# A change to a kernel

A Trainium2 kernel in raw Bass for eight cores. Each change is traced through the code before it is run; then its result is given, and at the end why.

## The inputs

From the reference program:

~~~python
D_MODEL = 1024
BATCH = 1
SEQ = 512
DEPTH = 2
CHUNK = 64
EPS = 1e-6
N_A_LAYERS = DEPTH // 2
N_B_LAYERS = DEPTH - N_A_LAYERS
SSM_EXPAND = 2
D_INNER = SSM_EXPAND * D_MODEL
SSM_HEAD_DIM = 64
N_SSM_HEADS = D_INNER // SSM_HEAD_DIM
N_SSM_GROUPS = 8
HEADS_PER_GROUP = N_SSM_HEADS // N_SSM_GROUPS
D_STATE = 128
SSM_CONV = 4
D_CONV_CH = D_INNER + 2 * N_SSM_GROUPS * D_STATE
D_IN_PROJ = D_INNER + D_CONV_CH + N_SSM_HEADS
ATT_HEAD_DIM = 64
N_Q_HEADS = D_MODEL // ATT_HEAD_DIM
N_KV_HEADS = 4
Q_PER_KV = N_Q_HEADS // N_KV_HEADS
Q_DIM = N_Q_HEADS * ATT_HEAD_DIM
KV_DIM = N_KV_HEADS * ATT_HEAD_DIM
WINDOW = 128
WINDOW_CHUNKS = WINDOW // CHUNK
D_FF = 2816
FFN_CONV = 3
kernel_name = "yoco_mamba2_swa_sink_convffn"
~~~

The reference program's inputs, by name, type and shape, before any split over the cores:

~~~text
x: float32 [1, 512, 1024]
a_norm_pre: float32 [1, 1024]
a_in_proj: float32 [1, 1024, 6176]
a_conv_w: float32 [1, 4, 4096]
a_conv_b: float32 [1, 4096]
a_dt_bias: float32 [1, 32]
a_a_log: float32 [1, 32]
a_d_skip: float32 [1, 32]
a_gate_norm: float32 [1, 2048]
a_out_proj: float32 [1, 2048, 1024]
a_norm_post: float32 [1, 1024]
kv_norm: float32 [1024]
w_kv: float32 [1024, 512]
b_kv: float32 [512]
b_norm_pre: float32 [1, 1024]
w_q: float32 [1, 1024, 1024]
b_q: float32 [1, 1024]
sinks: float32 [1, 16]
w_o: float32 [1, 1024, 1024]
b_o: float32 [1, 1024]
b_norm_post: float32 [1, 1024]
f_norm_pre: float32 [2, 1024]
f_up: float32 [2, 1024, 5632]
f_conv_w: float32 [2, 3, 5632]
f_conv_b: float32 [2, 5632]
f_down: float32 [2, 2816, 1024]
f_norm_post: float32 [2, 1024]
~~~

## The kernel

This version passes the check below. Parts that the changes do not touch are left out, as marked.

~~~python
from contextlib import ExitStack
import numpy as np
import concourse.bass as bass
from concourse import mybir
from concourse.alu_op_type import AluOpType as ALU
F32, F32R = mybir.dt.float32, mybir.dt.float32r
ACT = mybir.ActivationFunctionType
AX_X = mybir.AxisListType.X
EXP_SET = "natural_log_exp_and_others"
P = 128
CORES = 8
DM, SEQ, EPS = 1024, 512, 1e-6
KT = DM // P
# ... lines 14 to 22 left out
HALVES = 4
DOWN_HALVES = 3
EARLY = 4
GATE0, GATES = 3, 17
OUT = CH
NQ = OUT + 2
PAD = P - NQ
NV = 3 * CH
NU = NV + 2
HALO = 4
NC_ = NU + HALO
W0, WC0, V0, Q0T = SEQ - NU, SEQ - NC_, SEQ - NV, SEQ - NQ
L2 = 3 * SC - W0
CS0 = 2 * SC - 1
NCS, CW = SEQ - CS0, W0 - CS0
OUT_K = DI // P
GROUP_SLABS = 6
N_IN = NG * GROUP_SLABS
OUT0 = N_IN
U0 = OUT0 + OUT_K
D0 = U0 + 2 * FT
KV0 = D0 + FT
Q_FIRST = 6
KS0 = KV0 + Q_FIRST
VS0 = KV0 + KT + 2
O0 = VS0 + 2
U1 = O0 + KT
D1 = U1 + 2 * FT
N_SLABS = D1 + FT
# ... lines 52 to 58 stand in the diff
HALF_BANKS = ((7, 4), (5, 6))
VALUE_BANKS = ((5, 6), (2, 3))
MIX_BANKS = (0, 1)
APART_BANKS = (0, 3)
QUERY_BANKS = (2, 5)
MORE0 = OUT0 + RING
FURTHER0 = KV0 + RING + MORE
PLACES, _order = [], list(range(RING))
for _n in range(N_SLABS):
    if _n == MORE0:
        _order = [RING + i for i in range(MORE)] + _order
    if _n == FURTHER0:
        _order = [RING + MORE + i for i in range(FURTHER)] + _order
    _place = _order.pop(0)
    _held = [m for m in range(_n) if PLACES[m][0] == _place]
    PLACES.append((_place, _held[-1] if _held else None, len(_held) + 1))
    _order.append(_place)
_cols, _n = {}, 0
for _name, _count in (("a_pre", KT), ("a_conv", 4 * 32), ("a_convb", 32), ("a_gate", OUT_K), ("a_post", KT),
                      ("kvn", KT), ("b_kv", 4), ("b_pre", KT), ("b_q", KT), ("b_o", KT), ("b_post", KT),
                      ("f_pre", 2 * KT), ("f_conv", 2 * 3 * 2 * FT), ("f_convb", 2 * 2 * FT), ("f_post", 2 * KT)):
    _cols[_name] = _n
    _n += _count
COL, N_COLS = _cols, _n
def split_order(n):
    return n // GROUP_SLABS * 3 + n % GROUP_SLABS if n < N_IN and n % GROUP_SLABS < 3 else None
def gate_split(n):
    p = (n - U0) // 2
    return p - GATE0 if U0 <= n < D0 and (n - U0) % 2 == 0 and GATE0 <= p < GATE0 + GATES else None
# ... lines 88 to 107 left out
def sp_program(k, sp):
    def slab(n):
        place, before, _ = PLACES[n]
        if before is not None and split_order(before) is not None:
            sp.wait_ge(*k.lo_ready(before))
        elif before is not None and gate_split(before) is not None:
            sp.wait_ge(k.dlo_done, gate_split(before) + 1)
        elif before is not None and D0 <= before < KV0:
            sp.wait_ge(k.dlo_done, GATES + before - D0 + 1)
        elif before is not None:
            sp.wait_ge(k.slab_used, before + 1)
        elif n == MORE0:
            sp.wait_ge(k.slab_used, N_IN)
        elif n == FURTHER0:
            sp.wait_ge(k.slab_used, KV0)
        sp.dma_start(k.raw[place], k.d_slabs[n * P:(n + 1) * P, :]).then_inc(k.raw_loaded[place], 16)
# ... lines 124 to 129 left out
    slab(0)
    x_tiles(1, 2)
    slab(1)
    x_tiles(3, 4)
    slab(2)
# ... lines 135 to 141 left out
    for n in range(3, U0):
        slab(n)
    sp.dma_start(k.nsink[:, :], k.d_sinks.to_broadcast([NQ, 16])).then_inc(k.late_loaded, 16)
    sp.dma_start(k.amask[:, :], k.d_amask).then_inc(k.late_loaded, 16)
    sp.dma_start(k.colmask[:, :], k.d_colmask.to_broadcast([P, NQ])).then_inc(k.late_loaded, 16)
    sp.dma_start(k.rows[:, :], k.d_rows.to_broadcast([OUT, DM])).then_inc(k.late_loaded, 16)
    for n in range(U0, N_SLABS):
        slab(n)
    for half in range(2):
        sp.wait_ge(k.final_done, half + 1)
        t = slice(half * 512, (half + 1) * 512)
        sp.dma_start(k.d_out[:, t], k.down[:, half, :]).then_inc(k.stored, 16)
    sp.wait_ge(k.stored, 32)
def pool_program(k, pool):
    pool.memset(k.ones[:, :], 1.0).then_inc(k.ones_set, 1)
    pool.wait_ge(k.ones_set, 1)
    pool.affine_select(out=k.ident[:, :], in_=k.ones[:, :], compare_op=ALU.is_equal, fill=0.0,
                       base=0, pattern=[[1, P]], channel_multiplier=-1).then_inc(k.consts_ready, 1)
    pool.affine_select(out=k.tri[:, :], in_=k.ones[:, :], compare_op=ALU.is_ge, fill=0.0,
                       base=0, pattern=[[1, P]], channel_multiplier=-1).then_inc(k.consts_ready, 1)
    def add_squares(t, width):
        for c in range(1, KT):
            pool.wait_ge(k.bsq_done, 16 * t + KT + c + 1)
            if c > 1:
                pool.wait_ge(k.bsq_added, t * (KT - 1) + c - 1)
            before = k.stream_sums[:, 0:width] if c > 1 else k.sqs[:, 0, 0:width]
            pool.tensor_tensor(k.stream_sums[:, 0:width], before, k.sqs[:, c, 0:width], ALU.add).then_inc(k.bsq_added, 1)
    pool.wait_ge(k.slab_used, U0)
    pool.memset(k.o2[:, :, NQ:P], 0.0).then_inc(k.padded, 1)
    pool.memset(k.hs1[:, :, NQ:P], 0.0).then_inc(k.padded, 1)
    add_squares(0, NU)
# ... lines 173 to 179 stand in the diff
def low_slab(k, eng, n):
    i = split_order(n)
    eng.wait_ge(k.hi_act, i + 1)
    eng.tensor_tensor(k.wlo[i % HALVES][:, :], k.raw[PLACES[n][0]], k.whi[i % HALVES][:, :], ALU.subtract).then_inc(k.lo_ready(n)[0], 1)
def pe_program(k, pe):
    ps = k.ps
    def parts(n, c, w=P):
        s = split_order(n) % HALVES
        return k.whi[s][:, c * w:(c + 1) * w], k.wlo[s][:, c * w:(c + 1) * w]
    def full(n, c, bank):
        wh, wl = parts(n, c)
        pe.matmul(ps[:, bank, :], wh, k.hs[:, c, 0, :], start=(c == 0), stop=False)
        pe.matmul(ps[:, bank, :], wh, k.hs[:, c, 1, :], start=False, stop=False)
        return pe.matmul(ps[:, bank, :], wl, k.hs[:, c, 0, :], start=False, stop=(c == KT - 1))
    def window(n, c, bank):
        if n < GROUP_SLABS and n % GROUP_SLABS == 3:
            pe.wait_ge(k.window_done, c + 1)
        src = k.hw[:, c, :] if n % GROUP_SLABS == 3 else k.hw[:, c, HALO:]
        return pe.matmul(ps[:, bank, 0:src.shape[1]], weights(n, c), src, start=(c == 0), stop=(c == KT - 1))
    def slab_ready(n):
        if split_order(n) is not None:
            pe.wait_ge(*k.lo_ready(n))
        else:
            place, _, held = PLACES[n]
            pe.wait_ge(k.raw_loaded[place], 16 * held)
    def weights(n, c, w=P):
        return k.raw[PLACES[n][0]][:, c * w:(c + 1) * w]
    def slab(n, bank, block, between=None):
        slab_ready(n)
        for c in range(KT):
            last = block(n, c, bank)
            if between and c == KT // 2 - 1:
                between()
        last.then_inc(k.slab_used, 1)
    def first_slabs(jobs, parts_done, base, also=None, skew=0, lead=0):
        for step in range(KT + lead + skew * (len(jobs) - 1)):
            if step < KT:
                pe.wait_ge(parts_done, base + step + 1)
            if also:
                also(step)
            for j, (n, bank, block) in enumerate(jobs):
                c = step - lead - skew * j
                if not 0 <= c < KT:
                    continue
                if c == 0:
                    slab_ready(n)
                last = block(n, c, bank)
                if c == KT - 1:
                    last.then_inc(k.slab_used, 1)
    pe.wait_ge(k.ones_set, 1)
    pe.wait_ge(k.consts_ready, 2)
    def keep_clock(n, bank=7, at=0):
        for _ in range(n):
            last = pe.matmul(ps[:, bank, at:at + P], k.ones[:, :], k.ones[:, :], start=True, stop=True)
# ... lines 234 to 279 left out
    def ssd_5(g):
        pe.wait_ge(k.gsq_added, g + 1)
        pe.matmul(ps[:, 3, 0:NU], k.ones[:, :], k.gsq[0][:, :], start=True, stop=True).then_inc(k.gate_sums_ready, 1)
# ... lines 283 to 290 left out
    def in_proj_group(G):
        g = G - 1
        for j in range(GROUP_SLABS if G < NG else 2):
            n = G * GROUP_SLABS - 2 + j
            if n < GROUP_SLABS:
                slab(n, FIRST_BANKS[n], window)
# ... lines 297 to 306 left out
            slab(n, j % 3, window if j in (0, 1, 5) else full, first_turns if late and j == 3 else None)
# ... lines 308 to 316 left out
    def with_first_slabs(step):
# ... lines 318 to 324 left out
        if step == 0:
            keep_clock(WARM[5])
        if step == KT - 1:
            last.then_inc(k.dt_ready, 1)
        if step == SUM_STEP:
            pe.wait_ge(k.sq_added, KT)
            pe.matmul(ps[:, 6, :], k.ones[:, :], k.acc[:, :], start=True, stop=True).then_inc(k.sums_ready, 1)
    keep_clock(WARM[0])
    first_slabs([(j, FIRST_BANKS[j], full) for j in range(3)], k.lo_part_done, 0, with_first_slabs, 2, 1)
    slab(3, FIRST_BANKS[3], window)
# ... lines 335 to 340 left out
    def slab_rows(n, src, width):
        slab_ready(n)
        for m in range(KT):
            last = pe.matmul(ps[:, m, 0:width], weights(n, m), src, start=False, stop=False)
        last.then_inc(k.slab_used, 1)
    def tail_rows(n, srcs, width):
        for j in range(2):
            slab_ready(n + j)
        for m in range(KT):
            for j in range(2):
                last = pe.matmul(ps[:, m, 0:width], weights(n + j, m), srcs[j], start=False, stop=(j == 1))
                if m == KT - 1 and j == 0:
                    last.then_inc(k.slab_used, 1)
            last.then_inc(k.mix_ready if m < KT - 1 else k.slab_used, 1)
    pe.wait_ge(k.xbc_scaled, 4 * NG)
    for kk in range(EARLY):
        slab_ready(OUT0 + kk)
        pe.wait_ge(k.yn_done, kk + 1)
        out_part(kk, 2)
    keep_clock(WARM[3], 4)
    ssd_2(NG - 1)
    pe.wait_ge(k.z_scaled, 2 * NG)
    for kk in range(EARLY):
        out_part(kk, 0, 1)
        if kk == EARLY - 2:
            ssd_3(NG - 1)
            ssd_4(NG - 1)
    pe.wait_ge(k.y_done, 2 * NG - 1)
    for kk in range(EARLY):
        out_part(kk, 5, 7)
    ssd_5(NG - 1)
    pe.wait_ge(k.y_done, 2 * NG)
    for kk in range(EARLY):
        out_part(kk, 4, 6)
    pe.wait_ge(k.gate_copied, NG)
    for kk in range(EARLY):
        out_part(kk, 3).then_inc(k.slab_used, 1)
    for kk in range(EARLY, OUT_K - 2):
        pe.wait_ge(k.yn_done, kk + 1)
        slab_rows(OUT0 + kk, k.yn[:, kk, :], NU)
# ... lines 381 to 388 stand in the diff
    post_squares(0, NU)
    keep_clock(WARM[1], 7, 256).then_inc(k.warmed, 1)
    up = lambda n, c, bank: pe.matmul(ps[:, bank, 0:NU], weights(n, c), k.hs0[:, c, :], start=(c == 0), stop=(c == KT - 1))
    first_slabs([(U0 + j, j, up) for j in range(4)], k.part_done, 0, lambda step: step == KT and pre_squares(0, NU), 1)
    def gate_halves(p, bank):
        s = gate_split(U0 + 2 * p)
        if s == 0:
            pe.wait_ge(k.h0s_done, 8)
        pe.wait_ge(k.dlo_done, s + 1)
        for c in range(KT):
            wh, wl = (w[s % DOWN_HALVES][:, c * P:(c + 1) * P] for w in (k.dhi, k.dlo))
            both, high = k.h0s[:, c, :, :].rearrange("p s t -> p (s t)"), k.h0s[:, c, 0, :]
            end = c == KT - 1
            if not end:
                pe.matmul(ps[:, bank, 0:2 * NU], wh, both, start=(c == 0), stop=False)
            pe.matmul(ps[:, bank, 0:NU], wl, high, start=False, stop=False)
            if end:
                pe.matmul(ps[:, bank, 0:2 * NU], wh, both, start=False, stop=True).then_inc(k.slab_used, 1)
    for p in range(2, FT):
        if p >= 3:
            pe.wait_ge(k.u_done, p - 2)
        bank = 2 * (p % 3)
        if gate_split(U0 + 2 * p) is None:
            slab(U0 + 2 * p, bank, up)
        else:
            gate_halves(p, bank)
        slab(U0 + 2 * p + 1, bank + 1, up)
    last_up = [2 * (p % 3) + v for p in range(FT - 3, FT) for v in range(2)]
    def down_block(kk, m, start, stop):
        wh, wl = (w[(GATES + kk) % DOWN_HALVES][:, m * P:(m + 1) * P] for w in (k.dhi, k.dlo))
        pe.matmul(ps[:, m, 0:2 * NV], wh, k.f0[:, kk, :, :].rearrange("p s t -> p (s t)"), start=start, stop=False)
        return pe.matmul(ps[:, m, 0:NV], wl, k.f0[:, kk, 0, :], start=False, stop=stop)
    for kk in range(FT - 2):
        pe.wait_ge(k.f_lo_done, kk + 1)
        pe.wait_ge(k.dlo_done, GATES + kk + 1)
        for m in range(KT) if kk else (6, 7, *last_up):
            if kk == 0 and m in last_up[::2]:
                pe.wait_ge(k.u_done, FT - 2 + last_up.index(m) // 2)
            last = down_block(kk, m, kk == 0, False)
        last.then_inc(k.slab_used, 1)
    pe.wait_ge(k.f_lo_done, FT)
    pe.wait_ge(k.dlo_done, GATES + FT)
    for m in range(KT):
        last = down_block(FT - 2, m, False, False)
        if m == KT - 1:
            last.then_inc(k.slab_used, 1)
        down_block(FT - 1, m, False, True).then_inc(k.mix_ready if m < KT - 1 else k.slab_used, 1)
    kv = lambda n, c, bank: pe.matmul(ps[:, bank, 0:NV], weights(n, c), k.hk[:, c, :], start=(c == 0), stop=(c == KT - 1))
    def query_slab(t):
        n = KV0 + t if t < Q_FIRST else KV0 + t + 2
        slab_ready(n)
        for c in range(KT):
            if t == 0:
                pe.wait_ge(k.q_part_done, c + 1)
            last = pe.matmul(ps[:, QUERY_BANKS[t // 4] + t % 4 // 2, t % 2 * 2 * NQ:(t % 2 + 1) * 2 * NQ], weights(n, c), k.apart[:, c, :],
                             start=(c == 0), stop=(c == KT - 1))
        last.then_inc(k.slab_used, 1)
    pe.wait_ge(k.down_added, QUERY_BANKS[0] + 2)
    pe.wait_ge(k.q_h_done, KT)
    query_slab(0)
# ... lines 449 to 456 stand in the diff
        pe.wait_ge(k.kv_done, kt + 1)
        if u == 1:
            pe.wait_ge(k.kv_scaled, 2)
        if u >= 2:
            pe.wait_ge(k.masked, u - 1)
        if u == 3:
            pe.wait_ge(k.vtok_done, 1)
        for t in range(4):
            last = pe.matmul(ps[0:NQ, SCORE_BANKS[u][t // 2], (t % 2) * NV:(t % 2 + 1) * NV], k.qz[:, kt * 4 + t, h, :], k.kp[:, kt, :],
                             start=True, stop=True)
        last.then_inc(k.scores_ready, 1)
    def v_tokens():
        pe.wait_ge(k.masked, 2)
        pe.wait_ge(k.kv_done, 4)
        for kt in range(2):
            pe.transpose(ps[:, 4, kt * P:(kt + 1) * P], k.vp[:, kt, 0:P], k.ident[:, :])
            last = pe.transpose(ps[0:CH, 4, (2 + kt) * P:(3 + kt) * P], k.vp[:, kt, P:NV], k.ident[:, :])
        last.then_inc(k.vtok_ready, 1)
    def values(u):
        kt, h = u // 2, u % 2
        a, b = VALUE_BANKS[u % 2]
        pe.wait_ge(k.probs_done, u + 1)
        if u == 0:
            pe.wait_ge(k.qz_done, 4)
        if u == 1:
            pe.wait_ge(k.kv_scaled, 4)
        if u >= 2:
            pe.wait_ge(k.pta_done, u - 1)
            pe.wait_ge(k.ptb_done[0], u - 1)
        for t in range(4):
            c = slice(t * NQ, (t + 1) * NQ)
            pe.transpose(ps[:, a, c], k.probs[u][:, t, 0:P], k.ident[0:NQ, 0:NQ])
            last = pe.transpose(ps[0:CH, b, c], k.probs[u][:, t, P:NV], k.ident[0:NQ, 0:NQ])
        last.then_inc(k.pt_ready, 1)
    def mix_values(u):
        kt, h = u // 2, u % 2
        pe.wait_ge(k.pta_done, u + 1)
        pe.wait_ge(k.ptb_done[kt], h + 1)
        if h == 0:
            pe.wait_ge(k.masked, 3 + kt)
        r = slice(64 * h, 64 * h + 64)
        pe.matmul(ps[r, MIX_BANKS[kt], 0:4 * NQ], k.vtok[:, kt, r], k.pta[u % 2][:, :, :], start=True, stop=False)
        pe.matmul(ps[r, MIX_BANKS[kt], 0:4 * NQ], k.vtok[0:CH, 2 + kt, r], k.ptb[u % 2][:, :, :], start=False, stop=True).then_inc(k.o_ready, 1)
    def o_ready(kt):
        pe.wait_ge(k.o_done, kt + 1)
        if kt == 0:
            pe.wait_ge(k.masked, 4)
            pe.wait_ge(k.padded, 2)
        for j in range(4):
            slab_ready(O0 + 4 * kt + j)
    def o_columns(kt, *ms):
        for m in ms:
            for j in range(4):
                kk = 4 * kt + j
                last = pe.matmul(ps[:, HALF_BANKS[kt][m // 4], (m % 4) * P:(m % 4 + 1) * P], weights(O0 + kk, m), k.o2[:, kk, :],
                                 start=(j == 0), stop=(j == 3))
                if m == KT - 1:
                    last.then_inc(k.slab_used, 1)
# ... lines 515 to 524 stand in the diff
    v_tokens()
    values(0)
    values(1)
    scores(3)
    mix_values(0)
    mix_values(1)
    keep_clock(WARM[4], 3)
    o_ready(0)
    o_columns(0, 0, 1, 2, 3, 4, 5)
    values(2)
    values(3)
    o_columns(0, 6)
    mix_values(2)
    mix_values(3)
    o_columns(0, 7)
    o_ready(1)
    o_columns(1, *range(KT))
    def sum_squares(done, half, bank):
        pe.wait_ge(done, half + 1)
        for c in range(4 * half, 4 * half + 4):
            last = pe.matmul(ps[:, bank, 0:NQ], k.ones[:, :], k.sqs[:, c, 0:NQ], start=(c == 0), stop=(c == KT - 1))
        if half:
            last.then_inc(k.sq1_summed, 1)
    def up1_apart(i, cs):
        n = U1 + i
        slab_ready(n)
        for c in cs:
            if c % 4 == 0:
                pe.wait_ge(k.apart_done, c // 4 + 1)
            last = pe.matmul(ps[:, APART_BANKS[i % 2], i // 2 * 2 * NQ:(i // 2 + 1) * 2 * NQ], weights(n, c), k.apart[:, c, :],
                             start=(c == 0), stop=(c == KT - 1))
        if c == KT - 1:
            last.then_inc(k.slab_used, 1)
# ... lines 558 to 568 left out
    for ct in range(1, CT1):
        if ct >= 3:
            pe.wait_ge(k.u1_done, ct - 2)
        for i in range(4):
# ... lines 573 to 576 left out
            last.then_inc(k.slab_used, 1)
    def down_pair(p, ct):
        for e in range(2):
            last = pe.matmul(ps[OUT * e:OUT * e + OUT, 4 + ct, :], k.f1[:, 2 * p + e, :], weights(D1 + 2 * p + e, ct, 512),
                             start=(p == 0), stop=(p == FT // 2 - 1))
            if ct:
                last.then_inc(k.slab_used, 1)
# ... lines 584 to 603 left out
def act_program(k, act):
    ps = k.ps
    own = Steps(act, k.act_own)
    def high(G, j):
        n, i = G * GROUP_SLABS + j, 3 * G + j
        if i >= HALVES:
            act.wait_ge(k.slab_used, (i - HALVES) // 3 * GROUP_SLABS + (i - HALVES) % 3 + 1)
        place, _, held = PLACES[n]
        act.wait_ge(k.raw_loaded[place], 16 * held)
        act.activation(k.whi[i % HALVES][:, :], k.raw[place], ACT.Copy).then_inc(k.hi_act, 1)
# ... lines 614 to 624 left out
    for c in range(KT):
        act.wait_ge(k.x_loaded[c], 16)
        act.activation(k.hs[:, c, 0, :], k.h[:, c, :], ACT.Copy, scale=col(k, "a_pre", c)).then_inc(k.hi_part_done, 1)
        if c == 0:
            act.wait_ge(k.wdt_loaded, 16)
            act.activation(k.wdt_hi[:, :], k.wdt[:, :], ACT.Copy).then_inc(k.wdt_hi_done, 1)
# ... lines 631 to 670 left out
    def conv_silu(G, i):
# ... lines 672 to 676 left out
        act.activation(dst, k.cacc[1][:, 0:NU] if i == 3 else k.cacc[i % 2][:, :], ACT.Silu).then_inc(k.xbc_done, 1)
# ... lines 678 to 699 left out
    def b_tokens(g):
# ... lines 701 to 703 left out
        act.activation(k.btok[:, :, :], ps[:, 7, 0:3 * SC].rearrange("p (c n) -> p c n", c=3), ACT.Copy).then_inc(k.btok_done, 1)
    def gate_copy(g):
# ... lines 706 to 708 left out
        act.activation(k.grstd[:, :], ps[:, 3, 0:NU], ACT.Copy).then_inc(k.gate_copied, 1)
# ... lines 710 to 718 left out
    def in_group(G):
# ... lines 720 to 726 left out
        for j in range(2):
            act.wait_ge(k.z_scaled, g * 2 + j + 1)
            act.activation(k.sz[:, j, :], k.sz[:, j, :], ACT.Silu).then_inc(k.z_done, 1)
# ... lines 730 to 769 left out
    high(1, 2)
    for G in range(1, NG + 1):
        in_group(G)
    y_squares(NG - 1)
    gate_copy(NG - 1)
    gate_rstd(NG - 1)
    def mix_squares(t, end, width):
        def square(m, src):
            act.activation(k.sqs[:, m, 0:width], src[:, m, 0:width], ACT.Square).then_inc(k.bsq_done, 1)
        def added_square(m):
            act.wait_ge(k.down_added, m + 1)
            square(m, k.mix)
        for m in range(KT):
            if m < KT - 1:
                act.wait_ge(k.mix_ready, (KT - 1) * t + m + 1)
            else:
                act.wait_ge(k.slab_used, end)
            if t == 0:
                square(m, ps)
                continue
            act.activation(k.mix[:, m, 0:width], ps[:, m, width:2 * width], ACT.Copy).then_inc(k.low_copied, 1)
            if m:
                added_square(m - 1)
        if t:
            added_square(KT - 1)
        act.wait_ge(k.sq_summed, 2 * t + 1)
        rsqrt(k.rpost[:, 0:width], ps[:, 0, SUMS_AT[t]:SUMS_AT[t] + width]).then_inc(k.rstd_done, 1)
    def next_parts(t, name, off, dst, h0, width):
        for c in range(KT):
# ... lines 799 to 804 stand in the diff
    next_parts(0, "f_pre", 0, k.hs0, W0, NU)
    def high_half(i, n):
        place, _, held = PLACES[n]
        act.wait_ge(k.raw_loaded[place], 16 * held)
        act.activation(k.dhi[i % DOWN_HALVES][:, :], k.raw[place], ACT.Copy).then_inc(k.dhi_done, 1)
    def gate_high(p):
        if p - GATE0 >= DOWN_HALVES:
            act.wait_ge(k.slab_used, U0 + 2 * (p - DOWN_HALVES) + 1)
        high_half(p - GATE0, U0 + 2 * p)
    def down_high(kk):
        if kk >= DOWN_HALVES:
            act.wait_ge(k.slab_used, D0 + kk - DOWN_HALVES + 1)
# ... lines 817 to 832 stand in the diff
        for v in range(2):
# ... lines 834 to 845 stand in the diff
    for kk in range(DOWN_HALVES, FT):
        down_high(kk)
        if kk < DOWN_HALVES + KT:
            c = kk - DOWN_HALVES
            act.activation(k.apart[:, c, 0:NQ], k.h[:, c, Q0T:SEQ], ACT.Copy, scale=col(k, "b_pre", c)).then_inc(k.q_h_done, 1)
    act.preload_act_table_set(EXP_SET)
    mix_squares(1, KV0, NV)
    next_parts(1, "kvn", 0, k.hk, V0, NV)
    def kv_bias(i):
        act.wait_ge(k.kv_scaled, i + 1)
        dst = (k.kp if i < 2 else k.vp)[:, i % 2, :]
        act.activation(dst, k.kvs[i % 2][:, :], ACT.Identity, bias=col(k, "b_kv", i)).then_inc(k.kv_done, 1)
    def v_tokens():
        act.wait_ge(k.vtok_ready, 1)
        act.activation(k.vtok[:, 0:2, :], ps[:, 4, 0:2 * P].rearrange("p (k d) -> p k d", k=2), ACT.Copy)
        act.activation(k.vtok[0:CH, 2:4, :], ps[0:CH, 4, 2 * P:4 * P].rearrange("p (k d) -> p k d", k=2), ACT.Copy).then_inc(k.vtok_done, 1)
    def exp_scores(u):
        act.wait_ge(k.nmax_done, u + 1)
        for i in range(4):
            act.activation(k.probs[u][:, i, :], k.probs[u][:, i, :], ACT.Exp, bias=k.nmax[u][:, i:i + 1],
                           scale=CH ** -0.5, accum_out=k.psum_[u][:, i:i + 1])
        act.activation(k.esink[u][:, :], k.dsink[u][:, :], ACT.Exp).then_inc(k.exp_done, 1)
    def probs_by_keys(u):
        act.wait_ge(k.pt_ready, u + 1)
        if u < 2:
            act.activation(k.ptb[u][:, :, :].rearrange("p i q -> p (i q)"), ps[0:CH, VALUE_BANKS[u][1], 0:4 * NQ], ACT.Copy).then_inc(k.ptb_done[0], 1)
        if u >= 2:
            act.wait_ge(k.o_ready, u - 1)
        act.activation(k.pta[u % 2][:, :, :].rearrange("p i q -> p (i q)"), ps[:, VALUE_BANKS[u % 2][0], 0:4 * NQ], ACT.Copy).then_inc(k.pta_done, 1)
    def o_copy(kt):
        act.wait_ge(k.o_ready, 2 * kt + 2)
        act.activation(k.o2[:, kt * 4:kt * 4 + 4, 0:NQ], ps[:, MIX_BANKS[kt], 0:4 * NQ].rearrange("p (i q) -> p i q", i=4), ACT.Copy).then_inc(k.o_done, 1)
# ... lines 878 to 892 left out
    for half in range(2):
        act.wait_ge(k.mixt_done, half + 1)
        act.activation(k.sqs[:, 4 * half:4 * half + 4, 0:NQ], k.mixt[:, 4 * half:4 * half + 4, :], ACT.Square).then_inc(k.osq_done, 1)
    act.wait_ge(k.sq1_summed, 1)
    rsqrt(k.rpost1[:, :], ps[:, 7, 0:NQ]).then_inc(k.rcol_done, 1)
    for half in range(2):
        act.wait_ge(k.h1_done, half + 1)
        act.activation(k.sqs[:, 4 * half:4 * half + 4, 0:NQ], k.h1[:, 4 * half:4 * half + 4, :], ACT.Square).then_inc(k.h1sq_done, 1)
    act.wait_ge(k.sq1_summed, 2)
    rsqrt(k.rpre1[:, :], ps[:, 4, 0:NQ]).then_inc(k.rcol_done, 1)
    for ct in range(CT1):
# ... lines 904 to 913 left out
        act.activation(k.cv1[q][:, 0:2, :], k.cv1[q][:, 0:2, :], ACT.Silu).then_inc(k.f1silu_done, 1)
    act.preload_act_table_set(EXP_SET)
    def low_half(half):
        if half == 0:
            act.wait_ge(k.down_ready, 1)
        else:
            act.wait_ge(k.slab_used, N_SLABS)
        act.activation(k.lowd[:, half, :], ps[OUT:2 * OUT, 4 + half, :], ACT.Copy).then_inc(k.lowd_done, 1)
# ... lines 922 to 930 left out
def dve_program(k, dve):
    ps = k.ps
# ... lines 933 to 942 left out
    for c in range(KT):
        dve.wait_ge(k.hi_part_done, c + 1)
        dve.scalar_tensor_tensor(out=k.hs[:, c, 1, :], in0=k.h[:, c, :], scalar=col(k, "a_pre", c), in1=k.hs[:, c, 0, :],
                                 op0=ALU.mult, op1=ALU.subtract).then_inc(k.lo_part_done, 1)
        if c == 0:
            dve.wait_ge(k.wdt_hi_done, 1)
            dve.tensor_tensor(k.wdt_lo[:, :], k.wdt[:, :], k.wdt_hi[:, :], ALU.subtract).then_inc(k.wdt_lo_done, 1)
# ... lines 950 to 962 left out
    def scale_xbc(G, i):
        dve.wait_ge(k.slab_used, G * GROUP_SLABS + i + 1)
# ... lines 965 to 987 left out
    def scale_z(g, j):
        dve.wait_ge(k.slab_used, g * GROUP_SLABS + GROUP_SLABS - 1 + j)
# ... lines 990 to 996 left out
    def dt_steps():
# ... lines 998 to 1006 left out
        own.link(dve.tensor_tensor(k.dte[:, :], k.dte[:, :], k.dta[:, :], ALU.subtract))
    def decay_steps():
# ... lines 1009 to 1014 left out
        dve.tensor_tensor_scan(out=k.cs[:, :], data0=k.ones[:, :], data1=k.dta[:, :], initial=0.0,
# ... lines 1016 to 1123 left out
            scale_xbc(G, 3)
            low(G + 1, 2)
            conv(G, 3)
    dve.wait_ge(k.small_loaded, 16 * 4)
    scale_xbc(0, 0)
    dt_steps()
    scale_xbc(0, 1)
    decay_steps()
    conv(0, 1)
    dt_columns()
    scale_xbc(0, 2)
    scale_xbc(0, 3)
    conv(0, 2)
    conv(0, 3)
    for G in range(1, NG + 1):
        in_group(G)
    add_gate_squares(NG - 1)
    norm_y(NG - 1)
    def boundary(t, w_post, off, h0, width):
        dve.wait_ge(k.rstd_done, 2 + 2 * t)
        def scaled(c):
            if c == KT - 1 and t == 0:
                dve.wait_ge(k.warmed, 1)
            src = k.mix[:, c, 0:width] if t else ps[:, c, 0:width]
            own.done(dve.scalar_tensor_tensor(out=k.mix[:, c, 0:width], in0=src, scalar=col(k, w_post, off + c),
                                              in1=k.rpost[:, 0:width], op0=ALU.mult, op1=ALU.mult))
        scaled(0)
        for c in range(KT):
            own.wait()
# ... lines 1153 to 1165 stand in the diff
        dve.wait_ge(k.fsilu_done, p + 1)
        dve.wait_ge(k.fconv_done, 2 * p + 2)
        dve.tensor_tensor(k.cv[q][:, 0, :], k.cv[q][:, 0, :], k.cv[q][:, 1, :], ALU.mult).then_inc(k.f_prod_done, 1)
    def f_low(p):
        dve.wait_ge(k.f_hi_done, p + 1)
        dve.tensor_tensor(k.f0[:, p, 1, :], k.cv[p % 2][:, 0, :], k.f0[:, p, 0, :], ALU.subtract).then_inc(k.f_lo_done, 1)
    def low_half(i, n):
        dve.wait_ge(k.dhi_done, i + 1)
        dve.tensor_tensor(k.dlo[i % DOWN_HALVES][:, :], k.raw[PLACES[n][0]], k.dhi[i % DOWN_HALVES][:, :],
                          ALU.subtract).then_inc(k.dlo_done, 1)
    def down_low(kk):
        low_half(GATES + kk, D0 + kk)
    for p in range(FT):
        q, b = p % 2, 2 * (p % 3)
        if gate_split(U0 + 2 * p) is None:
            dve.wait_ge(k.slab_used, U0 + 2 * p + 2)
            dve.tensor_tensor(k.u[q][:, :, :], ps[:, b:b + 2, 0:NU], mid(k.rpre[:, 0:NU], 2), ALU.mult).then_inc(k.u_done, 1)
        else:
            dve.wait_ge(k.ulow_done, gate_split(U0 + 2 * p) + 1)
            own.link(dve.tensor_tensor(k.ulow[q][:, :], ps[:, b, 0:NU], k.ulow[q][:, :], ALU.add))
            dve.tensor_tensor(k.u[q][:, 0, :], k.ulow[q][:, :], k.rpre[:, 0:NU], ALU.mult)
            dve.wait_ge(k.slab_used, U0 + 2 * p + 2)
            dve.tensor_tensor(k.u[q][:, 1, :], ps[:, b + 1, 0:NU], k.rpre[:, 0:NU], ALU.mult).then_inc(k.u_done, 1)
        if p:
            f_product(p - 1)
        if gate_split(U0 + 2 * (p + 2)) is not None:
            low_half(p + 2 - GATE0, U0 + 2 * (p + 2))
        dve.wait_ge(k.u_done, p + 1)
        for s in (1, 2):
            for v in range(2):
                if s == 1:
                    dve.wait_ge(k.ftap0_done, 2 * p + v + 1)
                else:
                    dve.wait_ge(k.dve_own, own.n - 1 + v)
                w = col(k, "f_conv", (2 - s) * 2 * FT + p + v * FT)
                ins = dve.scalar_tensor_tensor(out=k.cv[q][:, v, :], in0=k.u[q][:, v, 2 - s:NU - s], scalar=w, in1=k.cv[q][:, v, :],
                                               op0=ALU.mult, op1=ALU.add)
                if s == 1:
                    own.done(ins)
                else:
# ... lines 1206 to 1215 stand in the diff
    f_low(FT - 1)
    for kk in range(DOWN_HALVES, FT):
        down_low(kk)
    dve.wait_ge(k.late_loaded, 16 * 4)
    own.link(dve.tensor_scalar(k.nsink[:, :], k.nsink[:, :], -1.0, None, ALU.mult))
    own.link(dve.tensor_tensor(k.wq[:, :], k.par[:, COL["f_post"]:COL["f_post"] + KT], k.par[:, COL["b_pre"]:COL["b_pre"] + KT], ALU.mult))
    dve.memset(k.qz[:, :, :, :], 0.0).then_inc(k.qz_zeroed, 1)
    for m in range(KT):
        dve.wait_ge(k.low_copied, m + 1)
        dve.tensor_tensor(k.mix[:, m, 0:NV], ps[:, m, 0:NV], k.mix[:, m, 0:NV], ALU.add).then_inc(k.down_added, 1)
        dve.wait_ge(k.down_added, m + 1)
        dve.tensor_scalar(k.apart[:, m, NQ:2 * NQ], k.mix[:, m, NV - NQ:NV], k.wq[:, m:m + 1], None, ALU.mult).then_inc(k.q_part_done, 1)
    boundary(1, "f_post", 0, V0, NV)
    dve.wait_ge(k.rstd_done, 5)
    def kv_scale(i):
        if i < 2:
            dve.wait_ge(k.slab_used, KS0 + i + 1)
        else:
            dve.wait_ge(k.slab_used, VS0 + i - 1)
            dve.wait_ge(k.kv_done, i - 1)
        dve.tensor_tensor(k.kvs[i % 2][:, :], ps[:, (0, 1, 2, 3)[i], 0:NV], k.rpre[:, 0:NV], ALU.mult).then_inc(k.kv_scaled, 1)
    def queries(kt):
        dve.wait_ge(k.slab_used, KV0 + (4, KT + 2)[kt])
        if kt:
            dve.wait_ge(k.qz_done, 2)
        bank = QUERY_BANKS[kt]
        src = ps[:, bank:bank + 2, 0:4 * NQ].rearrange("p b (i q) -> p b i q", i=2)
        for dst, at, r in ((k.qs, 0, k.rpre[:, NV - NQ:NV]), (k.qs2, NQ, k.rqboth[:, :])):
            for j in range(2):
                own.done(dve.tensor_tensor(dst[:, 2 * j:2 * j + 2, :], src[:, j, :, at:at + NQ], mid(r, 2), ALU.mult))
        own.wait()
        own.link(dve.tensor_tensor(k.qs[:, :, :], k.qs[:, :, :], k.qs2[:, :, :], ALU.add))
        b = k.par[:, COL["b_q"] + 4 * kt:COL["b_q"] + 4 * kt + 4].rearrange("p (i o) -> p i o", o=1)
        for h in range(2):
            r = slice(64 * h, 64 * h + 64)
            dve.tensor_tensor(k.qz[r, 4 * kt:4 * kt + 4, h, :], k.qs[r, :, :], b[r, :, :].to_broadcast([64, 4, NQ]), ALU.add).then_inc(k.qz_done, 1)
    def masked_max(u):
        dve.wait_ge(k.scores_ready, u + 1)
        kt, h = u // 2, u % 2
        for i, bank in enumerate(SCORE_BANKS[u]):
            own.done(dve.tensor_tensor(k.probs[u][:, 2 * i:2 * i + 2, :], ps[0:NQ, bank, 0:2 * NV].rearrange("p (i t) -> p i t", i=2),
                                       mid(k.amask[:, :], 2), ALU.add))
        own.wait()
        dve.tensor_reduce(out=k.rmax[u][:, :], in_=k.probs[u][:, :, :], axis=AX_X, op=ALU.max).then_inc(k.masked, 1)
        dve.wait_ge(k.masked, u + 1)
        sink = k.nsink[:, kt * 8 + h * 4:kt * 8 + h * 4 + 4]
        own.link(dve.scalar_tensor_tensor(out=k.nmax[u][:, :], in0=k.rmax[u][:, :], scalar=-(CH ** -0.5), in1=sink, op0=ALU.mult, op1=ALU.min))
        dve.tensor_tensor(k.dsink[u][:, :], k.nmax[u][:, :], sink, ALU.subtract).then_inc(k.nmax_done, 1)
    def normalise(u):
        dve.wait_ge(k.exp_done, u + 1)
        own.link(dve.tensor_tensor(k.den[u][:, :], k.psum_[u][:, :], k.esink[u][:, :], ALU.add))
        own.link(dve.reciprocal(k.den[u][:, :], k.den[u][:, :]))
        w = k.den[u][:, :].rearrange("p (i o) -> p i o", o=1).to_broadcast([NQ, 4, NV])
        dve.tensor_tensor(k.probs[u][:, :, :], k.probs[u][:, :, :], w, ALU.mult).then_inc(k.probs_done, 1)
    def probs_by_keys(u):
        dve.wait_ge(k.pt_ready, u + 1)
        dve.wait_ge(k.o_ready, u - 1)
        dve.tensor_copy(k.ptb[u % 2][:, :, :].rearrange("p i q -> p (i q)"), ps[0:CH, VALUE_BANKS[u % 2][1], 0:4 * NQ]).then_inc(k.ptb_done[1], 1)
    def by_tile(name, off, half):
        i = COL[name] + off + 4 * half
# ... lines 1276 to 1291 stand in the diff
    normalise(3)
    probs_by_keys(2)
    probs_by_keys(3)
    halves = [slice(0, 4), slice(4, 8)]
    def o_half(kt, half):
        return ps[:, HALF_BANKS[kt][half], :].rearrange("p (i q) -> p i q", i=4)[:, :, 0:NQ]
    own.done(dve.tensor_tensor(k.bf[:, :], k.par[:, COL["b_post"]:COL["b_post"] + KT], k.par[:, COL["f_pre"] + KT:COL["f_pre"] + 2 * KT], ALU.mult))
    for half, t in enumerate(halves):
        own.done(dve.tensor_tensor(k.apart[:, t, 0:NQ], k.h[:, t, Q0T:SEQ], by_tile("f_pre", KT, half), ALU.mult))
    dve.wait_ge(k.slab_used, O0 + 4)
    for half, t in enumerate(halves):
        own.done(dve.tensor_tensor(k.mixa[:, t, :], o_half(0, half), by_tile("b_o", 0, half), ALU.add))
    own.wait()
    for half, t in enumerate(halves):
        if half == 0:
            dve.wait_ge(k.half_ready, 1)
        else:
            dve.wait_ge(k.slab_used, U1)
        dve.tensor_tensor(k.mixt[:, t, :], o_half(1, half), k.mixa[:, t, :], ALU.add).then_inc(k.mixt_done, 1)
        dve.wait_ge(k.mixt_done, half + 1)
        bf = k.bf[:, 4 * half:4 * half + 4].rearrange("p (i o) -> p i o", o=1).to_broadcast([P, 4, NQ])
        dve.tensor_tensor(k.apart[:, t, NQ:2 * NQ], k.mixt[:, t, :], bf, ALU.mult).then_inc(k.apart_done, 1)
    for half, t in enumerate(halves):
        own.done(dve.tensor_tensor(k.mixw[:, t, :], k.mixt[:, t, :], by_tile("b_post", 0, half), ALU.mult))
    dve.wait_ge(k.rcol_done, 1)
    own.wait()
    def weigh(t):
        own.done(dve.tensor_tensor(k.mixw[:, t, :], k.mixw[:, t, :], mid(k.rpost1[:, :], 4), ALU.mult))
    weigh(halves[0])
# ... lines 1321 to 1337 left out
    for ct in range(CT1):
        q = ct % 2
        dve.wait_ge(k.slab_used, U1 + 4 * ct + 4)
# ... lines 1341 to 1379 left out
def trunk(nc, d_x, d_slabs, d_wdt, d_par, d_hpar, d_dskip, d_sinks, d_rows, d_dtmask, d_amask, d_colmask, d_out):
# ... lines 1381 to 1385 left out
    with ExitStack() as ctx:
# ... lines 1387 to 1393 left out
        k.ones, k.ident, k.tri = (sb(ctx, x, [P, P]) for x in ("ones", "ident", "tri"))
# ... lines 1395 to 1397 left out
        k.stream_sums, k.post_sums = k.sq
        with ExitStack() as st:
# ... lines 1400 to 1432 left out
            k.sqs, k.mix = sb(st, "sqs", [P, KT, NU]), sb(st, "mix", [P, KT, NU])
# ... lines 1434 to 1437 left out
            with ExitStack() as s2:
                k.hs0 = sb(s2, "hs0", [P, KT, NU])
# ... lines 1440 to 1442 left out
                k.u, k.cv = two(s2, "u", [P, 2, NU]), two(s2, "cv", [P, 2, NV])
                k.h0s, k.ulow = sb(s2, "h0s", [P, KT, 2, NU], F32R), two(s2, "ulow", [P, NU])
# ... lines 1445 to 1464 left out
        k.ps = ctx.enter_context(nc.psum_tensor("ps", [P, 8, 512], F32))
# ... lines 1466 to 1469 left out
        k.hi_act, k.scales_loaded, k.lo_dve, k.window_done, k.slab_used, k.act_own, k.dve_own = sems(
            "hi_act", "scales_loaded", "lo_dve", "window_done", "slab_used", "act_own", "dve_own")
# ... lines 1472 to 1487 left out
        k.mix_ready, k.bsq_done, k.bsq_added, k.sq_summed, k.h_done, k.part_done, k.warmed, k.padded = sems(
            "mix_ready", "bsq_done", "bsq_added", "sq_summed", "h_done", "part_done", "warmed", "padded")
        k.u_done, k.ftap0_done, k.fconv_done, k.fsilu_done, k.f_prod_done = sems(
            "u_done", "ftap0_done", "fconv_done", "fsilu_done", "f_prod_done")
        k.h0s_done, k.ulow_done = sems("h0s_done", "ulow_done")
        k.f_hi_done, k.f_lo_done, k.dhi_done, k.dlo_done, k.low_copied, k.down_added = sems(
            "f_hi_done", "f_lo_done", "dhi_done", "dlo_done", "low_copied", "down_added")
        k.q_h_done, k.q_part_done, k.post_added, k.kv_scaled, k.kv_done, k.vtok_ready, k.vtok_done, k.qz_zeroed, k.qz_done = sems(
            "q_h_done", "q_part_done", "post_added", "kv_scaled", "kv_done", "vtok_ready", "vtok_done", "qz_zeroed", "qz_done")
# ... lines 1497 to 1566 left out
    for core in range(CORES):
# ... lines 1568 to 1587 left out
~~~

## The check

Each version is built for the chip and then run in the instruction-level simulator with its race detector on. The run must end, and the outputs must be finite and agree with the reference within bounds. A version can fail by a data race, a semaphore race, a deadlock, NaN or inf, wrong values, a read of memory that it has not written, or a refusal by the build. The simulator fills memory that was never written with NaN and refuses most reads of bytes that still belong to an earlier tile.

## Change 1, to the kernel above

~~~diff
--- before.py
+++ after.py
@@ -52,7 +52,7 @@
 CT1 = 2 * DFF // 512
 SUM_STEP = 8
 FIRST_BANKS = (2, 0, 1, 7, 4, 5)
-WARM = (9, 10, 4, 8, 2, 10)
+WARM = (9, 6, 4, 8, 2, 10)
 LATE = 4
 SUMS_AT = (256, 0)
 SCORE_BANKS = ((7, 0), (1, 4), (7, 0), (1, 4))
@@ -173,7 +173,7 @@
     for m in range(1, KT):
         pool.wait_ge(k.bsq_done, 16 + m + 1)
         if m > 1:
-            pool.wait_ge(k.post_added, KT - 1 + m - 1)
+            pool.wait_ge(k.post_added, KT - 2 + m - 1)
         before = k.post_sums[:, 0:NV] if m > 1 else k.sqs[:, 0, 0:NV]
         pool.tensor_tensor(k.post_sums[:, 0:NV], before, k.sqs[:, m, 0:NV], ALU.add).then_inc(k.post_added, 1)
     add_squares(1, NV)
@@ -381,8 +381,12 @@
     pe.wait_ge(k.yn_done, OUT_K)
     tail_rows(OUT0 + OUT_K - 2, [k.yn[:, OUT_K - 2 + j, :] for j in range(2)], NU)
     def post_squares(t, width):
-        pe.wait_ge(k.post_added, (t + 1) * (KT - 1))
-        pe.matmul(ps[:, 0, SUMS_AT[t]:SUMS_AT[t] + width], k.ones[:, :], k.post_sums[:, 0:width], start=True, stop=True).then_inc(k.sq_summed, 1)
+        pe.wait_ge(k.post_added, KT - 2 + t * (KT - 1))
+        last = pe.matmul(ps[:, 0, SUMS_AT[t]:SUMS_AT[t] + width], k.ones[:, :], k.post_sums[:, 0:width], start=True, stop=(t == 1))
+        if t == 0:
+            pe.wait_ge(k.bsq_done, KT)
+            last = pe.matmul(ps[:, 0, SUMS_AT[t]:SUMS_AT[t] + width], k.ones[:, :], k.sqs[:, KT - 1, 0:width], start=False, stop=True)
+        last.then_inc(k.sq_summed, 1)
     def pre_squares(t, width):
         pe.wait_ge(k.bsq_added, t * (KT - 1) + KT - 1)
         pe.matmul(ps[:, 7, 0:width], k.ones[:, :], k.stream_sums[:, 0:width], start=True, stop=True).then_inc(k.sq_summed, 1)
@@ -449,8 +453,10 @@
     post_squares(1, NV)
     for t in range(1, Q_FIRST):
         query_slab(t)
-    first_slabs([(KS0, 0, kv), (KS0 + 1, 1, kv)], k.part_done, KT, None, 1)
+    pe.wait_ge(k.part_done, 2 * KT)
+    slab(KS0, 0, kv)
     pre_squares(1, NV)
+    slab(KS0 + 1, 1, kv)
     def scores(u):
         kt, h = u // 2, u % 2
         pe.wait_ge(k.qz_done, u + 1)
@@ -515,10 +521,9 @@
             if kt and m == 3:
                 last.then_inc(k.half_ready, 1)
     query_slab(6)
+    query_slab(7)
     scores(0)
     scores(1)
-    query_slab(7)
-    pe.wait_ge(k.qz_done, 2)
     for i in range(2):
         slab(VS0 + i, 2 + i, kv)
     scores(2)
@@ -799,6 +804,10 @@
             act.wait_ge(k.h_done, KT * t + c + 1)
             act.activation(dst[:, c, :], k.h[:, c, h0:SEQ], ACT.Copy, scale=col(k, name, off + c)).then_inc(k.part_done, 1)
             act.activation(k.sqs[:, c, 0:width], k.h[:, c, h0:SEQ], ACT.Square).then_inc(k.bsq_done, 1)
+        if t == 0:
+            act.wait_ge(k.part_done, KT)
+            for c in range(0, KT, 2):
+                act.activation(k.h0s[:, c:c + 2, 0, :], k.hs0[:, c:c + 2, :], ACT.Copy).then_inc(k.h0s_done, 1)
         act.wait_ge(k.sq_summed, 2 * t + 2)
         rsqrt(k.rpre[:, 0:width], ps[:, 7, 0:width]).then_inc(k.rstd_done, 1)
     mix_squares(0, U0, NU)
@@ -817,16 +826,14 @@
         else:
             act.wait_ge(k.slab_used, U0 + 2 * (GATE0 + GATES + kk - DOWN_HALVES) + 1)
         high_half(GATES + kk, D0 + kk)
-    for c in range(0, KT, 2):
-        act.activation(k.h0s[:, c:c + 2, 0, :], k.hs0[:, c:c + 2, :], ACT.Copy).then_inc(k.h0s_done, 1)
+    def gate_low_copy(p):
+        act.wait_ge(k.slab_used, U0 + 2 * p + 1)
+        act.activation(k.ulow[p % 2][:, :], ps[:, 2 * (p % 3), NU:2 * NU], ACT.Copy).then_inc(k.ulow_done, 1)
     def f_high(p):
         act.wait_ge(k.f_prod_done, p + 1)
         act.activation(k.f0[:, p, 0, :], k.cv[p % 2][:, 0, :], ACT.Copy).then_inc(k.f_hi_done, 1)
     for p in range(FT):
         q = p % 2
-        if gate_split(U0 + 2 * p) is not None:
-            act.wait_ge(k.slab_used, U0 + 2 * p + 1)
-            act.activation(k.ulow[q][:, :], ps[:, 2 * (p % 3), NU:2 * NU], ACT.Copy).then_inc(k.ulow_done, 1)
         act.wait_ge(k.u_done, p + 1)
         if p >= 2:
             act.wait_ge(k.f_lo_done, p - 1)
@@ -834,12 +841,14 @@
             tile = p + v * FT
             act.activation(k.cv[q][:, v, :], k.u[q][:, v, 2:NU], ACT.Identity, bias=col(k, "f_convb", tile),
                            scale=col(k, "f_conv", 2 * 2 * FT + tile)).then_inc(k.ftap0_done, 1)
-        act.wait_ge(k.fconv_done, 2 * p + 1)
-        act.activation(k.cv[q][:, 0, :], k.cv[q][:, 0, :], ACT.Silu).then_inc(k.fsilu_done, 1)
         if p:
             f_high(p - 1)
         if gate_split(U0 + 2 * (p + 3)) is not None:
             gate_high(p + 3)
+        if gate_split(U0 + 2 * (p + 1)) is not None:
+            gate_low_copy(p + 1)
+        act.wait_ge(k.fconv_done, 2 * p + 1)
+        act.activation(k.cv[q][:, 0, :], k.cv[q][:, 0, :], ACT.Silu).then_inc(k.fsilu_done, 1)
         if FT - 2 - DOWN_HALVES < p < FT - 1:
             down_high(p - FT + 1 + DOWN_HALVES)
     f_high(FT - 1)
@@ -1153,13 +1162,16 @@
             dve.tensor_tensor(k.h[:, c, h0:SEQ], k.h[:, c, h0:SEQ], k.mix[:, c, 0:width], ALU.add).then_inc(k.h_done, 1)
             if c + 1 < KT:
                 scaled(c + 1)
-    for m in range(1, KT):
+    for m in range(1, KT - 1):
         dve.wait_ge(k.bsq_done, m + 1)
         if m > 1:
             dve.wait_ge(k.post_added, m - 1)
         before = k.post_sums[:, 0:NU] if m > 1 else k.sqs[:, 0, 0:NU]
         dve.tensor_tensor(k.post_sums[:, 0:NU], before, k.sqs[:, m, 0:NU], ALU.add).then_inc(k.post_added, 1)
     boundary(0, "a_post", 0, W0, NU)
+    dve.wait_ge(k.h0s_done, KT // 2)
+    for c in range(0, KT, 2):
+        dve.tensor_tensor(k.h0s[:, c:c + 2, 1, :], k.hs0[:, c:c + 2, :], k.h0s[:, c:c + 2, 0, :], ALU.subtract).then_inc(k.h0s_done, 1)
     dve.wait_ge(k.rstd_done, 3)
     def f_product(p):
         q = p % 2
@@ -1206,10 +1218,6 @@
                     ins.then_inc(k.fconv_done, 1)
         if p:
             f_low(p - 1)
-        else:
-            dve.wait_ge(k.h0s_done, KT // 2)
-            for c in range(0, KT, 2):
-                dve.tensor_tensor(k.h0s[:, c:c + 2, 1, :], k.hs0[:, c:c + 2, :], k.h0s[:, c:c + 2, 0, :], ALU.subtract).then_inc(k.h0s_done, 1)
         if FT - 2 - DOWN_HALVES < p < FT - 1:
             down_low(p - FT + 1 + DOWN_HALVES)
     f_product(FT - 1)
@@ -1276,16 +1284,16 @@
         return k.par[:, i:i + 4].rearrange("p (i o) -> p i o", o=1).to_broadcast([P, 4, NQ])
     dve.wait_ge(k.qz_zeroed, 1)
     own.link(dve.tensor_tensor(k.rqboth[:, :], k.rpost[:, NV - NQ:NV], k.rpre[:, NV - NQ:NV], ALU.mult))
+    kv_scale(0)
     queries(0)
-    kv_scale(0)
     kv_scale(1)
+    queries(1)
     masked_max(0)
     masked_max(1)
-    queries(1)
+    kv_scale(2)
     normalise(0)
-    kv_scale(2)
+    kv_scale(3)
     normalise(1)
-    kv_scale(3)
     masked_max(2)
     masked_max(3)
     normalise(2)
~~~

### Trace

1. The diff, in order.
 - WARM[1] goes 10→6.
 - The Pool `post_added` base goes KT-1→KT-2.
 - `post_squares`: for t=0 a second matmul adds `sqs[:,7]` in bank 0.
 - The K slabs become separate, with `pre_squares(1)` (bank 7) between them.
 - `query_slab(7)` (bank 6) moves before the scores, and the `qz_done` 2 wait is dropped.
 - ACT writes `h0s` high parts inside `next_parts(0)`.
 - `gate_low_copy(p+1)` runs one iteration early, and Silu moves later.
 - The DVE post loop stops at m=6.
 - The `h0s` low parts are written before the `rstd_done` 3 wait.
 - DVE attention order: kv0, q0, kv1, q1, max0, max1, kv2, norm0, kv3, norm1.

2. `post_added` counts. DVE runs m=1..6, six increments, with its last internal wait `m - 1` = 5. PE at t=0 waits KT-2 = 6. Pool at t=1 with m=1 has no such wait. With m=2 it waits 7, which is six from DVE and one of its own. With m=7 it waits 12, and the total ends at 13. PE at t=1 waits 6+7 = 13. At t=1, could Pool overwrite `post_sums` before PE has read it? Pool waits `bsq_done` 18. ACT reaches that only after `act.wait_ge(k.sq_summed, 1)`, and that increment sits on PE's second matmul, which completes after the first. The order is closed.

3. Values and banks of the t=0 sum. `post_sums` holds squares 0..6. `pe.wait_ge(k.bsq_done, KT)` gives square 7 before the second matmul reads it. The first matmul has start=True in bank 0, columns 256 up, and the second has start=False on the same columns, so it adds there. The Trainium skill's PSUM page says a start clears bits and not data, so the mix columns of bank 0 stay readable. ACT's read of bank 0 ended before `post_added` reached 6, since DVE waited `bsq_done` 7. DVE's scaled reads wait for `rstd_done` 2, after the sum.

4. Does bank 7 lose its guard? `keep_clock(WARM[1], 7, 256)` writes bank 7, which ACT reads for square 7. The old `post_added` 7 implied `bsq_done` 8, and now the new explicit wait for 8 does the same before that write. DVE's bank 7 read still waits for `warmed`. Six matmuls still leave a last one to carry the increment. `sqs[:,7]` is rewritten in `next_parts(0)` only after `sq_summed` 1.

5. `h0s` on ACT. All eight `hs0` blocks are awaited by `act.wait_ge(k.part_done, KT)`, so the same-engine read-after-write has a completion wait. Four copies of two blocks bring `h0s_done` to 4. DVE waits for 4, then its four subtractions reach 8, which is what PE waits for at s=0. DVE increments only after its wait, so the value 4 can come only from ACT. Does anything ACT needs sit behind the new DVE wait? ACT needs `h_done` 8 from `boundary(0)`, which is earlier on DVE. The copies no longer follow `sq_summed` 2. That wait covered PE's `pre_squares` and Pool's sums in `stream_sums`, which lies in `k.sq`, outside the stack of `h0s`. Earlier PE readers of old bytes are closed by `slab_used` U0 before `mix_squares(0)` ends. The full address map is left out. `hs0`, in the same stack, is already written at that stage.

6. `gate_low_copy`. Gates are p=3..19. The calls come from iterations p=2..18, each for p+1, so all 17 occur in order; p=21 asks about D0, which gives None. At p=2 ACT waits `slab_used` U0+7. PE's `gate_halves(3)` needs `u_done` 1, `h0s_done` 8 and `dlo_done` 1. The last comes from DVE at p=1 via ACT's `gate_high(3)` at p=0. No cycle exists.
 Middle, p=10: the copy for 11 needs PE's gate slab 11, hence `u_done` 9 and `dlo_done` 9. DVE's low half for 11 runs at p=9 from ACT's high half at p=8. All are past. Last, p=18: gate 19 needs `dlo_done` 17, from DVE at p=17. That is past too.

7. Buffer reuse. The copy for p+1 overwrites `ulow[(p+1)%2]`, last read by DVE for p-1. ACT has passed `u_done` p+1, so that read is finished. PSUM: pair p+1 is in bank 2*((p+1)%3), and DVE touches it only after `ulow_done`. PE rewrites it for p+4 only after `u_done` p+2, which DVE gives after `ulow_done`. No two engines meet in the bank.

8. Silu after `f_high(p-1)`. `f_high(p-1)` waits `f_prod_done` p. DVE makes that in iteration p from `fsilu_done` p, which is the Silu of ACT iteration p-1. It does not need Silu p. DVE's `f_low(p-1)` needs `f_hi_done` p, now earlier. `cv[p%2]` is Silu'd after `fconv_done` 2p+1, as required. The final Silu at p=21 precedes `f_high(21)`. The order gate_high then down_high is kept, so the `dhi_done` counts hold.

9. PE K slabs. `part_done` 16 covers all of `hk`. ACT's bank 0 `rsqrt` preceded the `h_done` chain behind that value, so bank 0 is free; bank 1 was freed by `down_added`. `pre_squares(1)` needs Pool's 14 `bsq_added`, which need ACT squares and, behind them, PE work such as `post_squares(1)` that stands earlier in PE's program. The `slab_used` order stays KV0..KV0+5, KS0, KS0+1.

10. Queries and V. `query_slab(7)` is slab KV0+9 after KV0+8, the same slab order as before. Removed wait: slabs VS0, VS0+1 write banks 2 and 3, which `queries(0)` reads. `scores(1)` waits `pe.wait_ge(k.qz_done, u + 1)` = 2 ahead of them on PE, and `qz` is written after `own.wait()` on those reads. This closes the removed wait.

11. DVE attention order as a deadlock question. kv0 waits `slab_used` KS0+1 and q0 waits KV0+4. kv1 needs KS0+2, and q1 needs KV0+10, which PE reaches before `scores(0)`. `scores(0)` then needs `kv_done` 1 and `qz_done` 1, and `scores(1)` needs `kv_scaled` 2; all are available. Bank 0 for scores is free by `kv_done` 1. `qs` reuse in q1 has the `qz_done` 2 wait. kv2 needs VS0+1 and `kv_done` 1; kv3 needs VS0+2 and `kv_done` 2.

12. The ACT call order is left out. The old DVE order forced exp0 before kv_bias(2) and exp1 before kv_bias(3), or the passing kernel would have stuck. The new order issues kv2 and kv3 earlier than those needs, so an unchanged ACT order cannot block on them. `scores(2)` waits `masked` 1, and `v_tokens` waits `masked` 2 and `kv_done` 4, both reachable. `values(0)` waits `qz_done` 4 for banks 5 and 6; `values(1)` waits `kv_scaled` 4 for banks 2 and 3.

13. Weighing. No printed line leaves a hazard. The riskiest new access is the second sum matmul, with `keep_clock` on bank 7 behind it, and `pe.wait_ge(k.bsq_done, KT)` closes both. The early `h0s` write keeps some doubt because its addresses are not printed. The forecast is a pass.

Verdict before the run: it passes the check (chance of passing: 88 in 100).

### Result

The version passed the check. It also gave the right result on a Trainium2 chip.

## Why change 1 passed

A near version failed with a data race:

~~~text
RaceCondition: Single-core race (core 0)
READ(hs0) without proper synchronization with prior op WRITE(hs0) which is Activation instruction #304, but this READ is only synchronized with Activation instructions through #303.
Prior Instruction I-4388 : ACT Activation wait:S[h_done]>=1 out=[dt.float32@hs0_set:[[1552, 128], [1, 194]]] in=[dt.float32@h_set+318:[[4096, 128], [1, 194]], 0, dt.float32@par_set+236:[[620, 128], [1, 1]], 0] func=ActivationFunctionType.Copy  update:S[part_done]++1
[cut]
~~~

From that version to this one:

~~~diff
--- before.py
+++ after.py
@@ -806,4 +806,5 @@
             act.activation(k.sqs[:, c, 0:width], k.h[:, c, h0:SEQ], ACT.Square).then_inc(k.bsq_done, 1)
         if t == 0:
+            act.wait_ge(k.part_done, KT)
             for c in range(0, KT, 2):
                 act.activation(k.h0s[:, c:c + 2, 0, :], k.hs0[:, c:c + 2, :], ACT.Copy).then_inc(k.h0s_done, 1)
~~~

The easiest place to break was the moved group of `h0s` high copies. In the passing kernel they stood after `next_parts(0)`, so ACT had passed `act.wait_ge(k.sq_summed, 2 * t + 2)`. That increment follows PE's wait for `bsq_added` 7, whose last Pool add waited for `bsq_done` 16, a count raised after all eight `hs0` copies. The change puts the copies ahead of that wait. What orders them now is `act.wait_ge(k.part_done, KT)`.

The near version lacks only that line. Its message names the write as an ACT Copy to `hs0` with `wait:S[h_done]>=1` and `update:S[part_done]++1`, so it is block 0. The reading instruction is cut; likely it is the first ACT copy, of blocks 0 and 1. "Only synchronized … through #303" fits: ACT's last foreign wait is `h_done`, and DVE reached `boundary(0)` through `rstd_done` 2, raised by the rsqrt just before `next_parts`, so likely #303.

The deciding rule comes from the message: program order on ACT does not order a write before a later read. The skill's VectorE page agrees and reports a ScalarE accumulator read stale when the next op uses it as `scale`. Whether this farther copy reads stale on a chip was not run.

The trace in hindsight. The forecast was right. Step 5 decided it: it asked for a completion wait on ACT's own `hs0` writes and closed it with `act.wait_ge(k.part_done, KT)`. It did not say that the old `sq_summed` 2 wait had also ordered those writes, though it listed that wait's other uses. Step 13 put the greatest risk on the second sum matmul; the near version shows the `hs0` read to be a real one too.



Step 5 rested partly on the omitted address map, and step 12 on an ACT order inferred from the old DVE order. The pass settles both for the simulator: no overlap race and no deadlock. The correct chip result is consistent with this.

To carry over. When a block is moved ahead of a semaphore wait on its own engine, check whether that wait also ordered the block's reads after the same engine's earlier writes, and look for a completion wait covering every write it reads.
